# A change to a kernel

A Trainium2 kernel in Tile for eight cores. Each change is traced through the code before it is run; then its result is given, and at the end why.

## The inputs

From the reference program:

~~~python
D_MODEL = 1024
BATCH = 1
SEQ = 1024
DEPTH = 2
CTX_LEN = 256
GRID_W = 64
N_MIXERS = 2
EPS = 1e-6
N_MOD = 6
POOL_WINDOWS = (2, 4, 8, 16)
POOL_GROUPS = 4
POOL_GROUP_DIM = D_MODEL // POOL_GROUPS
MLSTM_HEADS = 8
MLSTM_V_DIM = D_MODEL // MLSTM_HEADS
MLSTM_QK_DIM = MLSTM_V_DIM // 2
MLSTM_QK_WIDTH = MLSTM_HEADS * MLSTM_QK_DIM
MLSTM_V_WIDTH = MLSTM_HEADS * MLSTM_V_DIM
MLSTM_IN_WIDTH = 2 * MLSTM_QK_WIDTH + 2 * MLSTM_V_WIDTH + 4 * MLSTM_HEADS
MLSTM_CHUNK = 64
D_FF = ((8 * D_MODEL // 3 + 255) // 256) * 256
CONV_K = 3
N_POOL_LAYERS = (DEPTH + 1) // 2
N_MLSTM_LAYERS = DEPTH // 2
kernel_name = 'hybrid_pool_mlstm_dit_block'
_drawn_inputs = setup_float32
def setup_float32(seed: int = 0) -> dict:
    key = jax.random.key(0)
    ks = jax.random.split(key, 20)
    nrm = jax.random.normal
    f32 = jnp.float32
    b_gate = jnp.concatenate([0.1 * nrm(ks[10], (N_MLSTM_LAYERS, 2 * MLSTM_HEADS), f32),
                              3.0 + 0.5 * nrm(ks[11], (N_MLSTM_LAYERS, 2 * MLSTM_HEADS), f32)], axis=-1)
    return {
        'x': nrm(ks[0], (BATCH, SEQ, D_MODEL), f32),
        'c': nrm(ks[1], (BATCH, D_MODEL), f32),
        'ctx': nrm(ks[2], (BATCH, CTX_LEN, D_MODEL), f32),
        'c_ctx': nrm(ks[3], (D_MODEL,), f32),
        'mod_w': nrm(ks[4], (DEPTH, D_MODEL, N_MOD * D_MODEL), f32) * D_MODEL ** -0.5,
        'mod_b': 0.02 * nrm(ks[5], (DEPTH, N_MOD * D_MODEL), f32),
        'norm_g': 1.0 + 0.05 * nrm(ks[6], (DEPTH, 4, D_MODEL), f32),
        'pool_w': nrm(ks[7], (N_POOL_LAYERS, POOL_GROUPS, POOL_GROUP_DIM, POOL_GROUP_DIM), f32) * POOL_GROUP_DIM ** -0.5,
        'pool_scale': 1.0 + 0.05 * nrm(ks[8], (N_POOL_LAYERS, D_MODEL), f32),
        'mlstm_w_in': nrm(ks[9], (N_MLSTM_LAYERS, D_MODEL, MLSTM_IN_WIDTH), f32) * D_MODEL ** -0.5,
        'mlstm_b_gate': b_gate,
        'mlstm_conv_w': nrm(ks[12], (N_MLSTM_LAYERS, CONV_K, CONV_K, 1, 2 * MLSTM_QK_WIDTH), f32) / CONV_K,
        'mlstm_conv_b': 0.02 * nrm(ks[13], (N_MLSTM_LAYERS, 2 * MLSTM_QK_WIDTH), f32),
        'mlstm_w_out': nrm(ks[14], (N_MLSTM_LAYERS, MLSTM_V_WIDTH, D_MODEL), f32) * MLSTM_V_WIDTH ** -0.5,
        'ffn_w_in': nrm(ks[15], (DEPTH, D_MODEL, 2 * D_FF), f32) * D_MODEL ** -0.5,
        'ffn_conv_w': nrm(ks[16], (DEPTH, CONV_K, CONV_K, 1, D_FF), f32) / CONV_K,
        'ffn_conv_b': 0.02 * nrm(ks[17], (DEPTH, D_FF), f32),
        'ffn_w_out': nrm(ks[18], (DEPTH, D_FF, D_MODEL), f32) * D_FF ** -0.5,
    }
def setup_float32(seed=0):
    import zlib
    import numpy as np
    out = dict(_drawn_inputs(seed))
    spreads = {}
    factors = {'ctx': 2.817, 'mlstm_conv_b': 5.006, 'ffn_conv_b': 5.22}
    for name, (base, spread) in spreads.items():
        noise = np.random.default_rng([zlib.crc32(name.encode()), seed]).standard_normal(out[name].shape)
        drawn = base * np.exp(spread * noise) if base else spread * noise
        out[name] = jnp.asarray(drawn.astype(out[name].dtype))
    for name, factor in factors.items():
        out[name] = (out[name] * factor).astype(out[name].dtype)
    return out
def setup_inputs():
    return {k: jnp.asarray(v).astype(jnp.bfloat16) for k, v in setup_float32(0).items()}
~~~

## The kernel

This version passes the check below. Parts that the changes do not touch are left out, as marked.

~~~python
import contextlib
import numpy as np
from concourse import mybir
import concourse.bass as bass
from concourse.replica_groups import get_cc_xor_peer_info
bf16 = mybir.dt.bfloat16
f32 = mybir.dt.float32
AF = mybir.ActivationFunctionType
ALU = mybir.AluOpType
GROUPS = [list(range(8))]
EPS = 1e-6
FW = (128, 128, 96)
FOFF = (0, 128, 256)
def input_shard_spec():
    s8 = ("core_a", "core_b", "hbm")
    return {
        "x": (None, s8, None),
        "mod_w": (None, None, s8),
        "mod_b": (None, s8),
        "ffn_conv_w": (None, None, None, None, s8),
        "ffn_conv_b": (None, s8),
    }
def _pool_matrix(n, win):
    pos = np.arange(n)
    lo = np.clip(pos - win // 2, 0, n)
    hi = np.clip(pos - win // 2 + win, 0, n)
    m = np.zeros((n, n), np.float32)
    for t in range(n):
        m[lo[t]:hi[t], t] = np.float32(1.0) / np.float32(hi[t] - lo[t])
        m[t, t] -= 1.0
    return m
# ... lines 32 to 70 left out
    trib = np.where(s[:, None] >= s[None, :], -1.0, 0.0)
    cf = np.concatenate([eye, edir, q, trif, trib], 1).astype(np.float32)
    return cb.astype(ml_dtypes.bfloat16), mc.astype(ml_dtypes.bfloat16), cf
def kernel(tc, ins, outs):
    nc = tc.nc
    with contextlib.ExitStack() as st:
        _body(tc, nc, ins, outs, st)
def _body(tc, nc, ins, outs, st):
# ... lines 79 to 81 left out
    psum = st.enter_context(tc.psum_pool(name="ps", bufs=8))
    ET = mybir.EngineType
    order = [None]
    def manual(*more):
        if order[0] is not None:
            order[0].__exit__(None, None, None)
        order[0] = tc.manual_schedule(engines={ET.PE, ET.Activation, ET.SP, *more})
        order[0].__enter__()
    st.callback(lambda: order[0].__exit__(None, None, None))
    manual()
    def T(shape, dt, name, tag=None):
        return pool.tile(shape, dt, name=name, tag=tag or name)
    def W(shape, dt, name):
        return (work1 if name in ("th", "zz", "sq", "yg", "rsl") else work).tile(shape, dt, name=name, tag=name)
    def PS(name="ps"):
        return psum.tile([128, 512], f32, name=name, tag="bank")
    def after(dma, inst):
        tc.add_manual_dep(
            dma.ins, inst.ins.name,
            mybir.DependencyInfo(mybir.DependencyClass.Sync, mybir.DependencyReason.DATA),
            reason="prefetch order")
    def coll(out, in_, stream=None, **kw):
        with tc.collective(replica_groups=GROUPS, shared_outs=[out], sems=1, stream=stream) as cc:
            (sem,) = cc.sems
            n = cc.remote_dma_broadcast_einops(out, in_, remote_sem=sem, **kw)
            cc.wait_inc(sem, n, acquire=[out])
    def coll_pieces(outs_, ins_, stream, **kw):
        with tc.collective(replica_groups=GROUPS, shared_outs=outs_, sems=len(outs_), stream=stream) as cc:
            n = [cc.remote_dma_broadcast_einops(o, i, remote_sem=sem, **kw)
                 for o, i, sem in zip(outs_, ins_, cc.sems)]
            for o, k, sem in zip(outs_, n, cc.sems):
                cc.wait_inc(sem, k, acquire=[o])
    mm = nc.tensor.matmul
    def warm(n):
        p = PS()
        for i in range(n):
            mm(p[:], lhsT=cb[:, 0:128], rhs=cb[:, 128:640], start=True, stop=True)
    act = nc.scalar.activation
    V = nc.vector
# ... lines 121 to 124 left out
    def table(name):
        nc.scalar.preload_act_table_set(name)
    EXPLN, SILU, EXPTANH = "natural_log_exp_and_others", "silu_and_others", "exp_and_others"
    RSQRT = "abs_reciprocal_sqrt_and_small"
# ... lines 129 to 163 left out
    identb = cb[:, 0:128]
# ... lines 165 to 168 left out
    identf = cf[:, 0:128]
# ... lines 170 to 174 left out
    wvog = T([128, 8, 260], bf16, "wvog")
# ... lines 176 to 183 left out
    for g in range(4):
        nc.sync.dma_start(out=bgate[:, g:g + 1],
                          in_=ins["mlstm_b_gate"][0:1, bass.ds(pid + 8 * g, 1)].to_broadcast([128, 1]))
    def load_mlstm(gate):
        ds = [nc.sync.dma_start(out=cb[:, 640:2048], in_=cb_d[:, 640:2048]),
              nc.sync.dma_start(out=cf[:], in_=cf_d[:, :]),
              nc.sync.dma_start(out=wqk[:, :, 0:64], in_=mwi[:, :, bass.ds(pid * 64, 64)]),
              nc.sync.dma_start(out=wqk[:, :, 64:128], in_=mwi[:, :, bass.ds(pid * 64 + 512, 64)]),
              nc.sync.dma_start(out=wvog[:, :, 0:128], in_=mwi[:, :, bass.ds(pid * 128 + 1024, 128)]),
              nc.sync.dma_start(out=wvog[:, :, 132:260], in_=mwi[:, :, bass.ds(pid * 128 + 2048, 128)])]
        for g in range(4):
            nc.sync.dma_start(out=wvog[:, :, 128 + g:129 + g], in_=mwi[:, :, bass.ds(pid + (3072 + 8 * g), 1)])
        for d in ds:
            after(d, gate)
# ... lines 198 to 201 left out
    one1 = T([1, 128], f32, "one1")
# ... lines 203 to 226 left out
    def mod_vectors(l):
        p = PS()
        for i in range(6):
            for k in range(8):
                mm(p[:, 2 * i:2 * i + 2], lhsT=modw[l][:, k, 128 * i:128 * i + 128], rhs=sT[:, k, :],
                   start=(k == 0), stop=(k == 7))
        mv = W([128, 6, 2], f32, "mv")
        V.tensor_tensor(mv[:], p[:, 0:12].rearrange("p (i v) -> p i v", v=2),
                        mbc[:, 6 * l:6 * l + 6].unsqueeze(2).to_broadcast([128, 6, 2]), op=ALU.add)
        coll(mods[l][:].rearrange("p j k v -> p (j k v)").rearrange("p (r f) -> p r f", r=8),
             mv[:].rearrange("p i v -> p (i v)"), stream="mod", repeat="R p f -> S p R f")
# ... lines 238 to 242 left out
    def G(l, j):
        return ng[:, (l * 4 + j) * 8:(l * 4 + j) * 8 + 8]
# ... lines 245 to 247 left out
    def mlstm_consts():
        for tap in range(9):
            nc.gpsimd.tensor_scalar(mdiag[:, tap, :], identb, mcol[:, tap:tap + 1], None, op0=ALU.mult)
        nc.gpsimd.tensor_copy(bg[:], bgate[:])
    fdc = T([128, 3, 3, 128], bf16, "fdc0", "fdc")
    def build_ctx_diag():
        for ft in range(3):
            for dx in range(3):
                nc.gpsimd.tensor_scalar(fdc[0:FW[ft], ft, dx, 0:FW[ft]], identb[0:FW[ft], 0:FW[ft]],
                                        fcw[0:FW[ft], ft, 3 + dx:4 + dx], None, op0=ALU.mult)
    NT = 160
    XT = T([128, 8, NT], f32, "XT")
    def rms_tok(src, n, name):
        junk = W([128, 8, 160], bf16, "sq")[:].rearrange("p k t -> p (k t)")[:, 0:1024]
        ss = T([128, 1], f32, name + "ss")
        act(junk[0:n], src[:], AF.Square, accum_out=ss[0:n])
        act(ss[0:n], ss[0:n], AF.Abs_reciprocal_sqrt, scale=1.0 / 1024, bias=epst[0:n])
        return ss
# ... lines 266 to 271 left out
    DTG = ((0, 1, 2), (3, 4, 5), (6, 7))
    def yview(p, n, nt):
        return p[:, 0:n * nt].rearrange("p (k t) -> p k t", t=nt)
# ... lines 275 to 290 left out
    def gvec(name, l, j, gj, one_plus):
        t = T([128, 8, 2], f32, name)
        gb = G(l, gj).unsqueeze(2).to_broadcast([128, 8, 2])
        if one_plus:
            gs1_inst.append(V.scalar_tensor_tensor(t[:], mods[l][:, j], 1.0, gb, op0=ALU.add, op1=ALU.mult))
        else:
            V.tensor_tensor(t[:], mods[l][:, j], gb, op=ALU.mult)
        return t
# ... lines 299 to 302 left out
    w0 = (nc.sync.dma_start(out=wg[0][:], in_=fwin[0][:, :, bass.ds(pid * 352 + 2816, 352)]),
          nc.sync.dma_start(out=wu[0][:], in_=fwin[0][:, :, bass.ds(pid * 352, 352)]))
# ... lines 305 to 328 left out
    def shift(l, j):
        t = T([128, 8, 2], bf16, "shb%d%d" % (l, j))
        V.tensor_copy(t[:], mods[l][:, j])
        return t
    def ffn_bias(l, sh=None):
        sh = sh or shift(l, 3)
        p = PS()
        for h, w in enumerate((wg[l], wu[l])):
            for ft in range(3):
                for k in range(8):
                    mm(p[0:FW[ft], 2 * (3 * h + ft):2 * (3 * h + ft) + 2], lhsT=w[:, k, FOFF[ft]:FOFF[ft] + FW[ft]],
                       rhs=sh[:, k, :], start=(k == 0), stop=(k == 7))
        t = T([128, 2, 3, 2], f32, "fb%d" % l)
        pv = p[:, 0:12].rearrange("p (h f v) -> p h f v", h=2, f=3)
        def store(copy=V.tensor_copy):
            copy(t[:, :, 0:2], pv[:, :, 0:2])
            copy(t[0:96, :, 2], pv[0:96, :, 2])
        return t, store
# ... lines 347 to 358 left out
    def rstd_from(pss, nt, name):
        r = W([128, nt], bf16, name)
        act(r[:], pss[:, 0:nt], AF.Abs_reciprocal_sqrt, scale=1.0 / 1024, bias=epst[:])
        return r
    PIECES = ((0,), (1,), (2, 3), (4, 5), (6, 7))
    class Chain:
        def __init__(self, br, nt, name, s3w=None, late=False):
            self.late = late
            self.br, self.nt, self.name, self.s3w = br, nt, name, s3w
            self.yb = W([128, 8, nt], bf16, "yg")
            self.sq = W([128, 8, nt], bf16, "sq")
            self.h = T([128, 8, nt], bf16, "h" + name, "us1")
            self.p3, self.p1, self.p2 = PS(), PS(), PS()
        def evac(self, gi, yv):
            dts = DTG[gi]
            n, s = len(dts), slice(dts[0], dts[-1] + 1)
            act(self.sq[:, s, :], yv[:, 0:n, :], AF.Square)
            if gi == 1 and self.late:
                self.yv1 = yv
                return
            if gi == 2 and self.late:
                self.copy(1, self.yv1)
            self.copy(gi, yv)
        def copy(self, gi, yv):
            dts, xgg = DTG[gi], self.br[3]
            n, s = len(dts), slice(dts[0], dts[-1] + 1)
            (V.tensor_copy if gi == 1 and not self.late else nc.scalar.copy)(self.yb[:, s, :], yv[:, 0:n, :])
            V.tensor_tensor(xgg[:, s, :], self.yb[:, s, :], xgg[:, s, :], op=ALU.mult)
            if gi == 0 or (gi == 1 and not self.late):
                self.scale(gi)
        def scale(self, gi):
            dts, ggs = DTG[gi], self.br[1]
            n, s = len(dts), slice(dts[0], dts[-1] + 1)
            for t0, t1, v in ((0, 128, 0), (128, self.nt, 1)):
                if t1 > t0:
                    V.tensor_tensor(self.h[:, s, t0:t1], self.yb[:, s, t0:t1],
                                    ggs[:, s, v:v + 1].to_broadcast([128, n, t1 - t0]), op=ALU.mult)
        def sums(self, gi):
            nt = self.nt
            for dt in DTG[gi]:
                w = onesb[:] if self.s3w is None else self.s3w[:, dt:dt + 1].to_broadcast([128, 128])
                mm(self.p3[:, 0:nt], lhsT=w, rhs=self.sq[:, dt, :], start=(dt == 0), stop=(dt == 7))
        def products(self, gi):
            gg, ggs, ggq, xgg, xgs = self.br
            nt = self.nt
            for dt in DTG[gi]:
                for t0, t1, v in ((0, 128, 0), (128, nt, 1)):
                    if t1 > t0:
                        mm(self.p2[:, t0:t1], lhsT=ggq[:, dt, v:v + 1].to_broadcast([128, 128]),
                           rhs=self.sq[:, dt, t0:t1], start=(dt == 0 and v == 0), stop=(dt == 7 and t1 == nt))
        def cross(self, gi):
            for dt in DTG[gi]:
                mm(self.p1[:, 0:self.nt], lhsT=onesb[:], rhs=self.br[3][:, dt, :], start=(dt == 0), stop=(dt == 7))
        def finish(self, fill):
# ... lines 413 to 427 left out
            def wide(r):
                return r[:].unsqueeze(1).to_broadcast([128, 2, nt])
# ... lines 430 to 440 left out
            hq = [pool.tile([128, 8, len(ks), nt], bf16, name="%s_%d" % (self.name, q), tag="hq%d" % q)
# ... lines 442 to 445 left out
            return [t[:, :, i, :] for t, ks in zip(hq, PIECES) for i in range(len(ks))]
        def update(self, q, add=True):
            gg, nt, yb, s = self.br[0], self.nt, self.yb, slice(2 * q, 2 * q + 2)
            for t0, t1, v in ((0, 128, 0), (128, nt, 1)):
                if t1 > t0:
                    V.tensor_tensor(yb[:, s, t0:t1], yb[:, s, t0:t1], gg[:, s, v:v + 1].to_broadcast([128, 2, t1 - t0]),
                                    op=ALU.mult)
            V.tensor_tensor(yb[:, s, :], yb[:, s, :], self.r1[:].unsqueeze(1).to_broadcast([128, 2, nt]), op=ALU.mult)
            if add:
                V.tensor_tensor(XT[:, s, 0:nt], XT[:, s, 0:nt], yb[:, s, :], op=ALU.add)
    def ffn_mid(l, hq, nt, fb, hooks):
        ctx = nt > 128
        aR = [pool.tile([128, 8, nt], bf16, name="aR%d_%d" % (l, ft), tag="aR%d" % ft) for ft in range(3)]
        aT = [pool.tile([128, 8, nt], bf16, name="aT%d_%d" % (l, ft), tag="aT%d" % ft) for ft in range(3)]
# ... lines 460 to 467 left out
        ACT_TAPS, DVE_TAPS = (1, 4, 7), (0, 2, 3, 5, 6, 8)
# ... lines 469 to 484 left out
        def store_g(ft, pp):
            fw = FW[ft]
            for hh in range(2):
                act(gpx[ft][0:fw, 1 + 8 * hh:9 + 8 * hh, 1:65],
                    pp[hh][0:fw, :].rearrange("p (r t) -> p r t", t=64), AF.Identity, bias=fb[0:fw, 0, ft, 0:1])
            if ctx:
                act(gpc[ft][0:fw, 1:257], pp[2][0:fw, 0:256], AF.Identity, bias=fb[0:fw, 0, ft, 1:2])
        def store_u(ft, pp):
            fw = FW[ft]
            for hh in range(2):
                act(us[ft][0:fw, 4 * hh:4 * hh + 4, 0:128], pp[hh][0:fw, :].rearrange("p (r t) -> p r t", t=128),
                    AF.Identity, bias=fb[0:fw, 1, ft, 0:1])
        def ctx_product(ft, pp):
            fw = FW[ft]
            if ctx:
                V.scalar_tensor_tensor(aT[ft][0:fw, :, 128:160], pp[2][0:fw, 0:256].rearrange("p (r t) -> p r t", t=32),
                                       fb[0:fw, 1, ft, 1:2], slc[ft][0:fw, :].rearrange("p (r t) -> p r t", t=32),
                                       op0=ALU.add, op1=ALU.mult)
        def conv_ctx(ft):
            if not ctx:
                return
            fw = FW[ft]
            pc = PS()
            for dx in range(3):
                mm(pc[0:fw, 0:256], lhsT=fdc[0:fw, ft, dx, 0:fw], rhs=gpc[ft][0:fw, dx:dx + 256],
                   start=(dx == 0), stop=(dx == 2))
            slc[ft] = T([128, 256], bf16, "slc%d" % ft)
            act(slc[ft][0:fw, :], pc[0:fw, 0:256], AF.Silu, bias=fcw[0:fw, ft, 18 + l:19 + l])
        def tap_args(ft, tap):
            fw, dy, dx = FW[ft], tap // 3, tap % 3
            return gpx[ft][0:fw, dy:dy + 16, dx:dx + 64], fcw[0:fw, ft, 9 * l + tap:9 * l + tap + 1]
        def act_taps(ft, which):
            for i in which:
                src, w = tap_args(ft, ACT_TAPS[i])
                act(pa[(3 * ft + i) % 4][0:FW[ft]], src, AF.Identity, scale=w)
        def conv_steps(ft):
            fw = FW[ft]
            a = acc[ft][0:fw]
            def prod(i):
                src, w = tap_args(ft, DVE_TAPS[i])
                V.tensor_scalar(a if i == 0 else pd[i % 3][0:fw], src, w, None, op0=ALU.mult)
            def add(p, sl=slice(0, 16)):
                V.tensor_tensor(a[:, sl], a[:, sl], p[0:fw, sl], op=ALU.add)
            prod(0)
# ... lines 529 to 540 left out
        def run(steps, n=99):
            for _ in range(n):
                next(steps, None)
        def silu(ft):
            fw = FW[ft]
            res = []
            for hh in range(2):
                sl = W([128, 512], bf16, "sl")[0:fw, :]
                act(sl.rearrange("p (r t) -> p r t", t=64), acc[ft][0:fw, 8 * hh:8 * hh + 8, :], AF.Silu,
                    bias=fcw[0:fw, ft, 18 + l:19 + l])
                res.append(sl)
            return res
        def finish(ft, sls):
            fw = FW[ft]
            for hh in range(2):
                rk = slice(4 * hh, 4 * hh + 4)
                V.tensor_tensor(aT[ft][0:fw, rk, 0:128], sls[hh].rearrange("p (r t) -> p r t", t=128),
                                us[ft][0:fw, rk, 0:128], op=ALU.mult)
            coll(aR[ft][0:fw], aT[ft][0:fw], stream="main", rearrange="R p S f -> S p R f")
# ... lines 560 to 567 left out
        c0, c1, c2 = conv_steps(0), conv_steps(1), conv_steps(2)
# ... lines 569 to 601 left out
    def load_wout(l, gate):
        w = pool.tile([128, 8, 3, 1024], bf16, name="wout%d" % l, tag="wout")
        src = ins["ffn_w_out"][l].rearrange("(r f) o -> f r o", f=352)
        for ft in range(3):
            for q in range(4):
                d = nc.sync.dma_start(out=w[0:FW[ft], 2 * q:2 * q + 2, ft, :],
                                      in_=src[FOFF[ft]:FOFF[ft] + FW[ft], 2 * q:2 * q + 2, :])
                if gate is not None:
                    after(d, gate)
        wout[l] = w
# ... lines 612 to 626 left out
        sl = slice(dts[0], dts[-1] + 1)
# ... lines 628 to 643 left out
    def fill0():
        pS = PS()
        for dt in range(8):
            mm(pS[:, 0:NT], lhsT=onesb[:], rhs=sqx[:, dt, :], start=(dt == 0), stop=(dt == 7))
        for ft in range(3):
            mm(pk[0:FW[ft], 32 * ft:32 * ft + 20], lhsT=fcr[:, FOFF[ft]:FOFF[ft] + FW[ft]], rhs=identb[0:20, 0:20],
               start=True, stop=True)
        mm(pk[:, 96:105], lhsT=mcr[:], rhs=identb[0:9, 0:9], start=True, stop=True)
        mm(pk[:, 112:113], lhsT=mcb[:], rhs=half1[:, 0:1], start=True, stop=True)
        fbs.append(ffn_bias(0, sh03))
        return pS
    hq = ch.finish(fill0)
# ... lines 656 to 668 left out
    def pre0(inst):
        for i in range(2):
            d = nc.sync.dma_start(out=modw[1][:, 4 * i:4 * i + 4, :], in_=mw_d[1][:, 4 * i:4 * i + 4, :])
            after(d, inst)
        load_wout(0, inst)
        load_mlstm(inst)
# ... lines 675 to 684 left out
    def shift_products():
        for vec in range(2):
            for k in range(8):
                mm(pvb[vec][:, 0:260], lhsT=sh[:, k, vec:vec + 1].to_broadcast([128, 128]), rhs=wvog[:, k, :],
                   start=(k == 0), stop=(k == 7))
        for k in range(8):
            mm(pqb[:, 0:2], lhsT=wqk[:, k, :], rhs=sh[:, k, :], start=(k == 0), stop=(k == 7))
    hq = ch.finish(shift_products)
    vb = T([128, 2, 260], f32, "vb")
# ... lines 694 to 701 left out
    wg[1] = T([128, 8, 352], bf16, "wg1", "wg")
    def load_late(gate):
        ds = [nc.sync.dma_start(out=wg[1][:], in_=fwin[1][:, :, bass.ds(pid * 352 + 2816, 352)]),
              nc.sync.dma_start(out=wu[1][:], in_=fwin[1][:, :, bass.ds(pid * 352, 352)])]
        ds += [nc.sync.dma_start(out=mwo[:, 4 * i:4 * i + 4, :],
                                 in_=ins["mlstm_w_out"][0].rearrange("(k p) o -> p k o", p=128)[:, 4 * i:4 * i + 4, :])
               for i in range(2)]
        for d in ds:
            after(d, gate)
        load_wout(1, gate)
    GL = T([128, 256], f32, "GL")
    nc.gpsimd.memset(GL[:], 0.0)
    GLb = T([128, 2, 256], bf16, "GLb")
    trib = T([128, 2, 2, 128], bf16, "trib", "xt")
    for d in range(2):
        for w in range(2):
            nc.gpsimd.tensor_copy(trib[:, d, w, :], tri[d])
    qs = T([128, 2, 1024], bf16, "qs")
    v1 = T([128, 10, 129], bf16, "v1", "cw")
    cmx = T([42, 128], f32, "cmx")
    nc.gpsimd.memset(cmx[:], 0.0)
    ends = T([42, 2], f32, "ends")
    nc.gpsimd.memset(ends[:], 0.0)
    nrl = T([42, 1], f32, "nrl")
    nc.gpsimd.memset(nrl[:], 0.0)
    at = T([128, 128], bf16, "at")
    nc.gpsimd.memset(at[:], 0.0)
    nrb = T([128, 2, 128], bf16, "nrb")
    nc.gpsimd.memset(nrb[:], 0.0)
    mrow = T([1, 64], f32, "mrow")
    nc.gpsimd.memset(mrow[:], 0.0)
    so = T([128, 8, 128], f32, "so", "aR0")
    hctx = T([128, 8, 8, 32], bf16, "hctx", "aR1")
    warm(7)
    manual(ET.DVE)
    V.memset(qs[64:128, 0, :], 0.0)
    V.memset(qs[0:64, 1, :], 0.0)
    V.memset(v1[:, :, 128:129], 1.0)
    pqk = [PS(), PS(), PS()]
    VT = ((2, 3, 4), (5, 6, 7), (8, 9), (0, 1))
    pvt = [PS() for _ in VT]
    for ks in PIECES:
        for k in ks:
            for hh in range(2):
                mm(pqk[hh][:].rearrange("p (r t) -> p r t", t=128), lhsT=wqk[:, k, :],
                   rhs=hq[k][:, 4 * hh:4 * hh + 4, 0:128], start=(k == 0), stop=(k == 7))
            mm(pqk[2][:, 0:256].rearrange("p (r t) -> p r t", t=32), lhsT=wqk[:, k, :],
               rhs=hq[k][:, :, 128:160], start=(k == 0), stop=(k == 7))
            nc.scalar.copy(hctx[:, k], hq[k][:, :, 128:160])
        if ks[-1] % 2:
            ch.update(ks[-1] // 2)
        for p, tiles in zip(pvt, VT):
            for j, i in enumerate(tiles):
                for k in ks:
                    lh = hctx[:, k, 4 * i:4 * i + 4, :].rearrange("p r t -> p (r t)") if i < 2 else hq[k][:, i - 2, 0:128]
                    ginst = mm(p[:, 132 * j:132 * j + 132], lhsT=lh, rhs=wvog[:, k, 0:132],
                               start=(k == 0 and j == 0), stop=(k == 7 and j == len(tiles) - 1))
    load_late(ginst)
    V.tensor_tensor(vb[:, :, 128:132], vb[:, :, 128:132], bg[:].unsqueeze(1).to_broadcast([128, 2, 4]), op=ALU.add)
    gg2 = gvec("gg2_1", 1, 5, 3, False)
    ggs = T([128, 2, 8], bf16, "ggs")
    V.tensor_copy(ggs[:, 0, :], gg2[:, :, 0])
    V.tensor_tensor(ggs[:, 1, :], gg2[:, :, 0], ggs[:, 0, :], op=ALU.subtract)
    NX = 128
    br = branch("_m", gg1, gs2, NX, ("fdc", "aT1"), (range(8),))
    mgx, mgc = gpx[0], gpc[0]
    act(mgc[:, 1:257], pqk[2][:, 0:256], AF.Identity, bias=qb[:, 1:2])
    for hh in range(2):
        act(mgx[:, 1 + 8 * hh:9 + 8 * hh, 1:65], pqk[hh][:].rearrange("p (r t) -> p r t", t=64), AF.Identity,
            bias=qb[:, 0:1])
    def vview(b):
        n = len(VT[b])
        return n, pvt[b][:, 0:132 * n].rearrange("p (j f) -> p j f", f=132), vb[:, 1 if b == 3 else 0]
    gcol = T([128, 10, 4], f32, "gcol")
    for b, tiles in enumerate(VT):
        n, pv, bias = vview(b)
        V.tensor_tensor(gcol[:, tiles[0]:tiles[-1] + 1, :], pv[:, :, 128:132],
                        bias[:, 128:132].unsqueeze(1).to_broadcast([128, n, 4]), op=ALU.add)
    gp = gcol[:].rearrange("p i (w d) -> p w d i", w=2)
    lfr = T([128, 2, 10], f32, "lfr")
# ... lines 782 to 785 left out
    V.scalar_tensor_tensor(lsa[:], lfr[:], -1.0, lfr[:], op0=ALU.mult, op1=ALU.max)
    act(lsa[:], lsa[:], AF.Exp, scale=-1.0)
    act(lsa[:], lsa[:], AF.Ln, bias=1.0)
    table(EXPTANH)
    V.tensor_copy(GL[:, 0:10], gp[:, 0, 0, :])
    V.tensor_copy(GL[:, 32:34], gp[:, 0, 1, 1::-1])
    V.tensor_copy(GL[:, 34:42], gp[:, 0, 1, 9:1:-1])
    V.scalar_tensor_tensor(GL[:, 64:256].rearrange("p (d x) -> p d x", x=96)[:, :, 0:10], lfr[:], 0.0, lsa[:],
                           op0=ALU.min, op1=ALU.subtract)
    V.tensor_copy(GLb[:, 0, :], GL[:])
    V.tensor_tensor(GLb[:, 1, :], GL[:], GLb[:, 0, :], op=ALU.subtract)
    for b, tiles in enumerate(VT):
        n, pv, bias = vview(b)
        V.tensor_tensor(v1[:, tiles[0]:tiles[-1] + 1, 0:128], pv[:, :, 0:128],
                        bias[:, 0:128].unsqueeze(1).to_broadcast([128, n, 128]), op=ALU.add)
    def token_proj(tiles, col, dest, bias):
        p = PS()
        n = len(tiles)
        pv = p[:, 0:128 * n].rearrange("p (c f) -> p c f", c=n)
        for c, i in enumerate(tiles):
            for k in range(8):
                if i < 2:
                    lh = hctx[:, k, 4 * i:4 * i + 4, :].rearrange("p r t -> p (r t)")
                else:
                    lh = hq[k][:, i - 2, 0:128]
                mm(pv[:, c, :], lhsT=lh, rhs=wvog[:, k, col:col + 128], start=(k == 0), stop=(k == 7))
        return lambda: V.tensor_tensor(dest, pv, bias.to_broadcast([128, n, 128]), op=ALU.add)
    def o_proj(tiles):
        return token_proj(tiles, 132, so[:, tiles[0] - 2:tiles[-1] - 1, :], vb[:, 0:1, 132:260])
    qk = T([128, 1280], bf16, "qk", "aT2")
    def conv_qk(out, n, taps, src, mid=None):
        p = PS()
        for j, tap in enumerate(taps):
            if mid is not None and j == 4:
                mid()
            o, s = src(p, tap)
            mm(o, lhsT=mdiag[:, tap, :], rhs=s, start=(j == 0), stop=False)
        mm(p[:, 0:n], lhsT=mcb[:], rhs=half1[:, 0:n], start=False, stop=True)
        th = W([128, 512], f32, "th")
        act(th[:, 0:n], p[:, 0:n], AF.Tanh)
        return lambda: V.scalar_tensor_tensor(out, th[:, 0:n], 1.0, p[:, 0:n], op0=ALU.add, op1=ALU.mult)
    def conv_x(hh, mid=None):
        return conv_qk(qk[:, 256 + 512 * hh:768 + 512 * hh], 512, range(9), lambda p, tap: (
            p[:].rearrange("p (r t) -> p r t", t=64),
            mgx[:, 8 * hh + tap // 3:8 * hh + tap // 3 + 8, tap % 3:tap % 3 + 64]), mid)
    thc = conv_qk(qk[:, 0:256], 256, (3, 4, 5), lambda p, tap: (p[:, 0:256], mgc[:, tap - 3:tap + 253]))
    pA = PS()
    for d in range(2):
        for part in range(2):
            mm(pA[0:42, 0:256], lhsT=GLb[:, part, 64 + 64 * d:106 + 64 * d], rhs=trib[:, d].rearrange("p w t -> p (w t)"),
               start=(d == 0 and part == 0), stop=False)
    for part in range(2):
        mm(pA[0:42, 0:128], lhsT=GLb[:, part, 0:42], rhs=identb, start=False, stop=(part == 1))
    F, B = slice(0, 10), slice(32, 42)
    u = T([42, 128], f32, "u")
    V.tensor_copy(u[:], pA[0:42, 0:128])
    V.tensor_tensor_scan(out=cmx[F, :], data0=u[F, :], data1=u[F, :], initial=-3e38, op0=ALU.max, op1=ALU.max)
    V.tensor_tensor_scan(out=cmx[B, ::-1], data0=u[B, ::-1], data1=u[B, ::-1], initial=-3e38, op0=ALU.max, op1=ALU.max)
    for sl, col in ((F, 127), (B, 0)):
        V.tensor_copy(ends[sl, 0:1], pA[sl, 128 + col:129 + col])
        V.tensor_copy(ends[sl, 1:2], cmx[sl, col:col + 1])
    thc()
    thl = conv_x(0)
    pB = PS()
    for w in range(2):
        mm(pB[0:1, 64 * w:64 * w + 42], lhsT=ends[:, w:w + 1], rhs=identf[0:42, 0:42], start=True, stop=True)
    crow = T([1, 42], f32, "crow")
    V.tensor_copy(crow[:], pB[0:1, 64:106])
    for d in range(2):
        V.tensor_tensor_scan(out=mrow[:, 32 * d + 1:32 * d + 11], data0=crow[:, 32 * d:32 * d + 10],
                             data1=pB[0:1, 32 * d:32 * d + 10], initial=0.0, op0=ALU.max, op1=ALU.subtract)
    thl()
    pC = PS()
    thh = conv_x(1, lambda: mm(pC[0:42, 0:1], lhsT=mrow[:, 0:42], rhs=one1[:, 0:1], start=True, stop=True))
    mp = T([42, 1], f32, "mp")
    V.tensor_copy(mp[:], pC[0:42, 0:1])
    nr = T([42, 128], f32, "nr")
    V.tensor_scalar(nr[:], cmx[:], mp[:], -1.0, op0=ALU.max, op1=ALU.mult)
    V.tensor_copy(nrl[F], nr[F, 127:128])
    V.tensor_copy(nrl[B], nr[B, 0:1])
    emt = T([42, 128], f32, "emt")
    V.tensor_tensor(emt[:], nr[:], pA[0:42, 128:256], op=ALU.add)
    wend = T([42, 128], f32, "wend")
    act(wend[:], u[:], AF.Exp, bias=nrl[:])
    act(emt[:], emt[:], AF.Exp)
    acol = T([42, 1], f32, "acol")
    act(acol[:], nrl[:], AF.Exp, bias=mp[:])
    act(at[0:42, :], nr[:], AF.Exp, bias=mp[:])
    aq = T([42, 10], f32, "aq")
    thh()
    V.tensor_scalar(aq[:], Qsel[0:42, :], acol[:], None, op0=ALU.mult)
    kq = T([128, 1024], bf16, "kq")
    kw = T([128, 2, 10, 64], bf16, "kw")
    def kq_half(hh):
        p = PS()
        mm(p[:], lhsT=swap, rhs=qk[:, 256 + 512 * hh:768 + 512 * hh], start=True, stop=True)
        nc.scalar.copy(kq[:, 512 * hh:512 * hh + 512], p[:])
    def k_turn(lo, hi):
        p = PS()
        for i in range(lo, hi):
            mm(p[:, 64 * (i - lo):64 * (i - lo) + 64], lhsT=qk[64:128, 128 * i:128 * i + 128], rhs=swap[64:128, 0:64],
               start=True, stop=True)
        def weigh(a, b):
            for d in range(2):
                top = 64 + (43 if a > 1 else 33) - a
                wv = tcol[:, 64 + a:64 + b] if d == 0 else tcol[:, top:top - (b - a):-1]
                V.tensor_tensor(kw[:, d, a:b, :], p[:, 64 * (a - lo):64 * (b - lo)].rearrange("p (i k) -> p i k", k=64),
                                wv.unsqueeze(2).to_broadcast([128, b - a, 64]), op=ALU.mult)
        return weigh
    wlo = k_turn(0, 6)
    kq_half(0)
    pD = PS()
    for w, t in enumerate((u, wend, emt)):
        mm(pD[:, 64 * w:64 * w + 42], lhsT=t[:], rhs=identf[0:42, 0:42], start=True, stop=True)
    mm(pD[:, 192:202], lhsT=edir[0:42, :], rhs=aq[:], start=True, stop=True)
    whi = k_turn(6, 10)
    kq_half(1)
    tcol = T([128, 202], f32, "tcol")
    V.tensor_copy(tcol[:, 64:106], pD[:, 64:106])
    wlo(0, 2)
    wlo(2, 6)
    whi(6, 10)
    V.tensor_copy(tcol[:, 192:202], pD[:, 192:202])
    V.tensor_copy(tcol[:, 0:42], pD[:, 0:42])
    V.tensor_copy(tcol[:, 128:170], pD[:, 128:170])
    ast = tcol[:, 192:202]
    V.tensor_copy(nrb[0:42, 0, :], nr[:])
    V.tensor_tensor(nrb[0:42, 1, :], nr[:], nrb[0:42, 0, :], op=ALU.subtract)
    def row(d, c):
        return 2 + c if d == 0 else 41 - c
    dw = T([128, 2, 8, 128], bf16, "dw", "aR2")
    sw = T([128, 2, 8, 128], bf16, "sw", "aT0")
    def dweights(hh, d):
        p = PS()
        mm(p[:].rearrange("p (c t) -> p c t", c=4), lhsT=identb, rhs=masks[d].unsqueeze(1).to_broadcast([128, 4, 128]),
           start=True, stop=False)
        for c4 in range(4):
            rw = row(d, 4 * hh + c4)
            for part in range(2):
                mm(p[:, 128 * c4:128 * c4 + 128], lhsT=identb[:, rw:rw + 1].to_broadcast([128, 128]), rhs=nrb[:, part, :],
                   start=False, stop=(c4 == 3 and part == 1))
        for c4 in range(4):
            c = 4 * hh + c4
            act(dw[:, d, c, :], p[:, 128 * c4:128 * c4 + 128], AF.Exp, bias=tcol[:, row(d, c):row(d, c) + 1])
    def scores(hh):
        p = PS()
        for c4 in range(4):
            c = 4 * hh + c4
            mm(p[:, 128 * c4:128 * c4 + 128], lhsT=kq[0:64, 128 * c:128 * c + 128],
               rhs=qk[0:64, 256 + 128 * c:384 + 128 * c], start=True, stop=True)
        def weigh():
            for d in range(2):
                V.tensor_tensor(sw[:, d, 4 * hh:4 * hh + 4, :], dw[:, d, 4 * hh:4 * hh + 4, :],
                                p[:].rearrange("p (c t) -> p c t", t=128), op=ALU.mult)
        return weigh
    seqb = [1, 0, 9, 8, 7, 6, 5, 4, 3, 2]
    def qscaled(hh):
        p = PS()
        for c in range(4):
            mm(p[:, 128 * c:128 * c + 128], lhsT=E2[:, 128 * (4 * hh + c):128 * (4 * hh + c) + 128], rhs=at[:],
               start=True, stop=True)
        sl = slice(512 * hh, 512 * hh + 512)
        nc.scalar.copy(atb[:, sl], p[:])
        nc.gpsimd.tensor_tensor(qs[0:64, 0, sl], atb[0:64, sl], qk[0:64, 256 + 512 * hh:768 + 512 * hh], op=ALU.mult)
        nc.gpsimd.tensor_tensor(qs[64:128, 1, sl], atb[64:128, sl], kq[64:128, sl], op=ALU.mult)
    Cb = T([128, 8, 129], bf16, "Cb")
    atb = T([128, 1024], bf16, "atb", "us1")
    qscaled(0)
    pst = [PS() for _ in range(3)]
    for j in range(9):
        o = pst[j // 3][:, 129 * (j % 3):129 * (j % 3) + 129]
        mm(o[0:64], lhsT=kw[:, 0, j, :], rhs=v1[:, j, :], start=True, stop=True)
        lastg = mm(o[64:128], lhsT=kw[:, 1, seqb[j], :], rhs=v1[:, seqb[j], :], start=True, stop=True)
    qscaled(1)
    w0 = scores(0)
    dweights(0, 0)
    dweights(0, 1)
    Call = T([128, 8, 129], f32, "Call", "poolw")
    V.tensor_copy(Call[:, 0, :], pst[0][:, 0:129])
    for j in range(1, 9):
        V.scalar_tensor_tensor(Call[:, j % 8, :], Call[:, j - 1, :], ast[:, j:j + 1],
                               pst[j // 3][:, 129 * (j % 3):129 * (j % 3) + 129], op0=ALU.mult, op1=ALU.add)
    nc.scalar.copy(Cb[:, 0:3, :], Call[:, 1:4, :])
    nc.scalar.copy(Cb[:, 3:7, :], Call[:, 4:8, :])
    nc.scalar.copy(Cb[:, 7, :], Call[:, 0, :])
    hsT = T([128, 8, 128], bf16, "hsT", "h")
    hsA = T([128, 8, 128], bf16, "hsA", "kw")
    def outputs(cs):
        res = []
        for c in cs:
            p = PS()
            for d in range(2):
                o = p[:, 129 * d:129 * d + 129]
                mm(o, lhsT=sw[:, d, c, :], rhs=v1[:, 2 + c, :], start=True, stop=False)
                jj = c if d == 0 else 7 - c
                mm(o, lhsT=qs[:, d, 128 * c:128 * c + 128], rhs=Cb[:, jj, :], start=False, stop=True)
            res.append(p)
        return res
    def normalise(cs, ps):
        den = W([128, 4, 2], f32, "den")
        for i in range(4):
            act(den[:, i, :], ps[i][:, 128:258:129], AF.Abs)
        t0 = W([128, 4, 128], f32, "t0")
        for i in range(4):
            nc.scalar.copy(t0[:, i, :], ps[i][:, 0:128])
        return den, t0
    def gate(cs):
        s = slice(cs[0], cs[0] + 4)
        act(so[:, s, :], so[:, s, :], AF.Tanh, scale=0.5)
        nc.gpsimd.tensor_scalar(so[:, s, :], so[:, s, :], 0.5, 0.5, op0=ALU.mult, op1=ALU.add)
    def combine(cs, ps, den, t0):
        for i, c in enumerate(cs):
            V.tensor_tensor(den[:, i, :], den[:, i, :], tcol[:, 130 + c:170 - c:39 - 2 * c], op=ALU.max)
        rec = W([128, 4, 2], f32, "rec")
        V.reciprocal(rec[:], den[:])
        V.tensor_tensor(rec[:, :, 1], rec[:, :, 1], den[:, :, 0], op=ALU.mult)
        hs = hsA[:, cs[0]:cs[0] + 4, :]
        for i in range(4):
            V.scalar_tensor_tensor(t0[:, i, :], ps[i][:, 129:257], rec[:, i, 1:2], t0[:, i, :],
                                   op0=ALU.mult, op1=ALU.add)
        for i, c in enumerate(cs):
            V.scalar_tensor_tensor(hs[:, i, :], t0[:, i, :], rec[:, i, 0:1], so[:, c, :], op0=ALU.mult, op1=ALU.mult)
        return hs
    def turn(cs, hs):
        for h in range(2):
            p2 = PS()
            for i in range(2):
                mm(p2[:, 128 * i:128 * i + 128], lhsT=hs[:, 2 * h + i, :], rhs=identb, start=True, stop=True)
            c0 = cs[2 * h]
            nc.scalar.copy(hsT[:, c0:c0 + 2, :], p2[:, 0:256].rearrange("p (c t) -> p c t", t=128))
    lo, hi = (0, 1, 2, 3), (4, 5, 6, 7)
    olo = o_proj((2, 3, 4, 5))
    w0()
    olo()
    plo = outputs(lo)
    nlo = normalise(lo, plo)
    gate(lo)
    dweights(1, 0)
    dweights(1, 1)
    w1 = scores(1)
    hlo = combine(lo, plo, *nlo)
    ohi = o_proj((6, 7, 8, 9))
    w1()
    ohi()
    pxt = [PS(), PS()]
    def xt_turn(a, b):
        for dt in range(a, b):
            mm(pxt[dt // 4][:, 128 * (dt % 4):128 * (dt % 4) + 128], lhsT=XT[:, dt, 0:128], rhs=identf,
               start=(dt % 4 == 0), stop=False)
    xt_turn(0, 2)
    phi = outputs(hi)
    nhi = normalise(hi, phi)
    gate(hi)
    turn(lo, hlo)
    fb, fb_store = ffn_bias(1)
    xt_turn(2, 6)
    hhi = combine(hi, phi, *nhi)
    fb_store()
    turn(hi, hhi)
    pg = [PS(), PS()]
    for hh in range(2):
        for i in range(4):
            for part in range(2):
                mm(pg[hh][:, 128 * i:128 * i + 128], lhsT=ggs[:, part, 4 * hh + i:4 * hh + i + 1].to_broadcast([128, 128]),
                   rhs=identb, start=(part == 0), stop=(part == 1))
    ggb = T([128, 1024], f32, "ggb", "kq")
    for hh in range(2):
# ... lines 1053 to 1058 left out
    ch = Chain(br, NX, "hq2")
    for gi, dts in enumerate(DTG):
        p = PS()
        v = yview(p, 3, NX)
        for i, dt in enumerate(dts):
            for R in range(8):
                mm(v[:, i, :], lhsT=mwo[:, R, dt * 128:dt * 128 + 128], rhs=hsR[:, R, :], start=(R == 0), stop=(R == 7))
        ch.evac(gi, v)
    hq = ch.finish(lambda: warm(4))
    table(SILU)
    for q in range(4):
        ch.update(q, add=False)
    xtok = T([128, 1024], f32, "xtok", "kw")
    def turn_y(inst):
        for dt in range(8):
            mm(pxt[dt // 4][:, 128 * (dt % 4):128 * (dt % 4) + 128], lhsT=ch.yb[:, dt, :], rhs=identb,
               start=False, stop=(dt % 4 == 3))
    def store_x():
        for hh in range(2):
            nc.scalar.copy(xtok[:, 512 * hh:512 * hh + 512], pxt[hh][:])
# ... lines 1079 to 1083 left out
    COLS = ((0, 512), (512, 256), (768, 256))
# ... lines 1085 to 1087 left out
        for p, (c0, n) in zip(pd, COLS):
# ... lines 1089 to 1094 left out
    for i, (p, (c0, n)) in enumerate(zip(pd, COLS)):
# ... lines 1096 to 1104 left out
        sl = slice(256 * q, 256 * q + 256)
# ... lines 1106 to 1122 left out
    for hh in range(2):
# ... lines 1124 to 1127 left out
~~~

## The check

Each version is built for the chip and then run in the instruction-level simulator with its race detector on. The run must end, and the outputs must be finite and agree with the reference within bounds. A version can fail by a data race, a semaphore race, a deadlock, NaN or inf, wrong values, a read of memory that it has not written, or a refusal by the build. The simulator fills memory that was never written with NaN and refuses most reads of bytes that still belong to an earlier tile. Tile gives a tile its slot at its first write; tiles of one tag take their slots in the order in which the code first writes them, while other ready work may be reordered; a deadlock over slots is found when the kernel is built.

## Change 1, to the kernel above

~~~diff
--- before.py
+++ after.py
@@ -726,7 +726,7 @@
     nc.gpsimd.memset(nrl[:], 0.0)
     at = T([128, 128], bf16, "at")
     nc.gpsimd.memset(at[:], 0.0)
-    nrb = T([128, 2, 128], bf16, "nrb")
+    nrb = T([128, 4, 128], bf16, "nrb")
     nc.gpsimd.memset(nrb[:], 0.0)
     mrow = T([1, 64], f32, "mrow")
     nc.gpsimd.memset(mrow[:], 0.0)
@@ -794,48 +794,56 @@
                            op0=ALU.min, op1=ALU.subtract)
     V.tensor_copy(GLb[:, 0, :], GL[:])
     V.tensor_tensor(GLb[:, 1, :], GL[:], GLb[:, 0, :], op=ALU.subtract)
-    for b, tiles in enumerate(VT):
+    def store_v(b):
         n, pv, bias = vview(b)
+        tiles = VT[b]
         V.tensor_tensor(v1[:, tiles[0]:tiles[-1] + 1, 0:128], pv[:, :, 0:128],
                         bias[:, 0:128].unsqueeze(1).to_broadcast([128, n, 128]), op=ALU.add)
-    def token_proj(tiles, col, dest, bias):
+    vbo = T([128, 128], bf16, "vbo")
+    V.tensor_copy(vbo[:], vb[:, 0, 132:260])
+    def o_proj(c0):
         p = PS()
-        n = len(tiles)
-        pv = p[:, 0:128 * n].rearrange("p (c f) -> p c f", c=n)
-        for c, i in enumerate(tiles):
-            for k in range(8):
-                if i < 2:
-                    lh = hctx[:, k, 4 * i:4 * i + 4, :].rearrange("p r t -> p (r t)")
-                else:
-                    lh = hq[k][:, i - 2, 0:128]
-                mm(pv[:, c, :], lhsT=lh, rhs=wvog[:, k, col:col + 128], start=(k == 0), stop=(k == 7))
-        return lambda: V.tensor_tensor(dest, pv, bias.to_broadcast([128, n, 128]), op=ALU.add)
-    def o_proj(tiles):
-        return token_proj(tiles, 132, so[:, tiles[0] - 2:tiles[-1] - 1, :], vb[:, 0:1, 132:260])
+        pv = p[:].rearrange("p (c f) -> p c f", c=4)
+        def part(cs, last):
+            for c in cs:
+                for k in range(8):
+                    mm(pv[:, c, :], lhsT=hq[k][:, c0 + c, 0:128], rhs=wvog[:, k, 132:260],
+                       start=(c == 0 and k == 0), stop=False)
+            if last:
+                mm(pv, lhsT=identb, rhs=vbo[:].unsqueeze(1).to_broadcast([128, 4, 128]), start=False, stop=True)
+        def gate():
+            sl = slice(c0, c0 + 4)
+            act(so[:, sl, :], pv, AF.Tanh, scale=0.5)
+            nc.gpsimd.tensor_scalar(so[:, sl, :], so[:, sl, :], 0.5, 0.5, op0=ALU.mult, op1=ALU.add)
+        return part, gate
     qk = T([128, 1280], bf16, "qk", "aT2")
-    def conv_qk(out, n, taps, src, mid=None):
+    def conv_qk(out, n, taps, src, buf, mid=None, at=4):
         p = PS()
         for j, tap in enumerate(taps):
-            if mid is not None and j == 4:
+            if mid is not None and j == at:
                 mid()
             o, s = src(p, tap)
             mm(o, lhsT=mdiag[:, tap, :], rhs=s, start=(j == 0), stop=False)
         mm(p[:, 0:n], lhsT=mcb[:], rhs=half1[:, 0:n], start=False, stop=True)
-        th = W([128, 512], f32, "th")
+        th = W([128, n], f32, buf)
         act(th[:, 0:n], p[:, 0:n], AF.Tanh)
         return lambda: V.scalar_tensor_tensor(out, th[:, 0:n], 1.0, p[:, 0:n], op0=ALU.add, op1=ALU.mult)
-    def conv_x(hh, mid=None):
+    def conv_x(hh, mid, at):
         return conv_qk(qk[:, 256 + 512 * hh:768 + 512 * hh], 512, range(9), lambda p, tap: (
             p[:].rearrange("p (r t) -> p r t", t=64),
-            mgx[:, 8 * hh + tap // 3:8 * hh + tap // 3 + 8, tap % 3:tap % 3 + 64]), mid)
-    thc = conv_qk(qk[:, 0:256], 256, (3, 4, 5), lambda p, tap: (p[:, 0:256], mgc[:, tap - 3:tap + 253]))
-    pA = PS()
-    for d in range(2):
+            mgx[:, 8 * hh + tap // 3:8 * hh + tap // 3 + 8, tap % 3:tap % 3 + 64]), ("yg", "th")[hh], mid, at)
+    thc = conv_qk(qk[:, 0:256], 256, (3, 4, 5), lambda p, tap: (p[:, 0:256], mgc[:, tap - 3:tap + 253]), "sq")
+    pA, pB, pC = PS(), PS(), PS()
+    def decay_sums():
+        for d in range(2):
+            for part in range(2):
+                mm(pA[0:42, 0:256], lhsT=GLb[:, part, 64 + 64 * d:106 + 64 * d],
+                   rhs=trib[:, d].rearrange("p w t -> p (w t)"), start=(d == 0 and part == 0), stop=False)
         for part in range(2):
-            mm(pA[0:42, 0:256], lhsT=GLb[:, part, 64 + 64 * d:106 + 64 * d], rhs=trib[:, d].rearrange("p w t -> p (w t)"),
-               start=(d == 0 and part == 0), stop=False)
-    for part in range(2):
-        mm(pA[0:42, 0:128], lhsT=GLb[:, part, 0:42], rhs=identb, start=False, stop=(part == 1))
+            mm(pA[0:42, 0:128], lhsT=GLb[:, part, 0:42], rhs=identb, start=False, stop=(part == 1))
+    thl = conv_x(0, decay_sums, 6)
+    store_v(0)
+    store_v(1)
     F, B = slice(0, 10), slice(32, 42)
     u = T([42, 128], f32, "u")
     V.tensor_copy(u[:], pA[0:42, 0:128])
@@ -844,19 +852,20 @@
     for sl, col in ((F, 127), (B, 0)):
         V.tensor_copy(ends[sl, 0:1], pA[sl, 128 + col:129 + col])
         V.tensor_copy(ends[sl, 1:2], cmx[sl, col:col + 1])
+    def turn_ends():
+        for w in range(2):
+            mm(pB[0:1, 64 * w:64 * w + 42], lhsT=ends[:, w:w + 1], rhs=identf[0:42, 0:42], start=True, stop=True)
+    thh = conv_x(1, turn_ends, 6)
+    thl()
     thc()
-    thl = conv_x(0)
-    pB = PS()
-    for w in range(2):
-        mm(pB[0:1, 64 * w:64 * w + 42], lhsT=ends[:, w:w + 1], rhs=identf[0:42, 0:42], start=True, stop=True)
     crow = T([1, 42], f32, "crow")
     V.tensor_copy(crow[:], pB[0:1, 64:106])
     for d in range(2):
         V.tensor_tensor_scan(out=mrow[:, 32 * d + 1:32 * d + 11], data0=crow[:, 32 * d:32 * d + 10],
                              data1=pB[0:1, 32 * d:32 * d + 10], initial=0.0, op0=ALU.max, op1=ALU.subtract)
-    thl()
-    pC = PS()
-    thh = conv_x(1, lambda: mm(pC[0:42, 0:1], lhsT=mrow[:, 0:42], rhs=one1[:, 0:1], start=True, stop=True))
+    mm(pC[0:42, 0:1], lhsT=mrow[:, 0:42], rhs=one1[:, 0:1], start=True, stop=True)
+    store_v(2)
+    store_v(3)
     mp = T([42, 1], f32, "mp")
     V.tensor_copy(mp[:], pC[0:42, 0:1])
     nr = T([42, 128], f32, "nr")
@@ -874,6 +883,9 @@
     aq = T([42, 10], f32, "aq")
     thh()
     V.tensor_scalar(aq[:], Qsel[0:42, :], acol[:], None, op0=ALU.mult)
+    for i, t in enumerate((nr, u)):
+        V.tensor_copy(nrb[0:42, 2 * i, :], t[:])
+        V.tensor_tensor(nrb[0:42, 2 * i + 1, :], t[:], nrb[0:42, 2 * i, :], op=ALU.subtract)
     kq = T([128, 1024], bf16, "kq")
     kw = T([128, 2, 10, 64], bf16, "kw")
     def kq_half(hh):
@@ -892,8 +904,10 @@
                 V.tensor_tensor(kw[:, d, a:b, :], p[:, 64 * (a - lo):64 * (b - lo)].rearrange("p (i k) -> p i k", k=64),
                                 wv.unsqueeze(2).to_broadcast([128, b - a, 64]), op=ALU.mult)
         return weigh
+    olo, glo = o_proj(0)
     wlo = k_turn(0, 6)
     kq_half(0)
+    olo((0, 1), False)
     pD = PS()
     for w, t in enumerate((u, wend, emt)):
         mm(pD[:, 64 * w:64 * w + 42], lhsT=t[:], rhs=identf[0:42, 0:42], start=True, stop=True)
@@ -905,12 +919,8 @@
     wlo(0, 2)
     wlo(2, 6)
     whi(6, 10)
-    V.tensor_copy(tcol[:, 192:202], pD[:, 192:202])
-    V.tensor_copy(tcol[:, 0:42], pD[:, 0:42])
-    V.tensor_copy(tcol[:, 128:170], pD[:, 128:170])
+    V.tensor_copy(tcol[:, 128:202], pD[:, 128:202])
     ast = tcol[:, 192:202]
-    V.tensor_copy(nrb[0:42, 0, :], nr[:])
-    V.tensor_tensor(nrb[0:42, 1, :], nr[:], nrb[0:42, 0, :], op=ALU.subtract)
     def row(d, c):
         return 2 + c if d == 0 else 41 - c
     dw = T([128, 2, 8, 128], bf16, "dw", "aR2")
@@ -923,10 +933,12 @@
             rw = row(d, 4 * hh + c4)
             for part in range(2):
                 mm(p[:, 128 * c4:128 * c4 + 128], lhsT=identb[:, rw:rw + 1].to_broadcast([128, 128]), rhs=nrb[:, part, :],
-                   start=False, stop=(c4 == 3 and part == 1))
-        for c4 in range(4):
-            c = 4 * hh + c4
-            act(dw[:, d, c, :], p[:, 128 * c4:128 * c4 + 128], AF.Exp, bias=tcol[:, row(d, c):row(d, c) + 1])
+                   start=False, stop=False)
+        sel = identb[:, row(d, 4 * hh):row(d, 4 * hh) + 4] if d == 0 else identb[:, row(d, 4 * hh):row(d, 4 * hh) - 4:-1]
+        for part in range(2):
+            mm(p[:].rearrange("p (c t) -> p c t", c=4), lhsT=nrb[:, 2 + part, :],
+               rhs=sel.unsqueeze(2).to_broadcast([128, 4, 128]), start=False, stop=(part == 1))
+        act(dw[:, d, 4 * hh:4 * hh + 4, :], p[:].rearrange("p (c t) -> p c t", c=4), AF.Exp)
     def scores(hh):
         p = PS()
         for c4 in range(4):
@@ -950,21 +962,28 @@
         nc.gpsimd.tensor_tensor(qs[64:128, 1, sl], atb[64:128, sl], kq[64:128, sl], op=ALU.mult)
     Cb = T([128, 8, 129], bf16, "Cb")
     atb = T([128, 1024], bf16, "atb", "us1")
+    dweights(0, 0)
+    dweights(0, 1)
     qscaled(0)
+    olo((2, 3), True)
+    glo()
     pst = [PS() for _ in range(3)]
     for j in range(9):
         o = pst[j // 3][:, 129 * (j % 3):129 * (j % 3) + 129]
         mm(o[0:64], lhsT=kw[:, 0, j, :], rhs=v1[:, j, :], start=True, stop=True)
-        lastg = mm(o[64:128], lhsT=kw[:, 1, seqb[j], :], rhs=v1[:, seqb[j], :], start=True, stop=True)
+        mm(o[64:128], lhsT=kw[:, 1, seqb[j], :], rhs=v1[:, seqb[j], :], start=True, stop=True)
+    w0 = scores(0)
     qscaled(1)
-    w0 = scores(0)
-    dweights(0, 0)
-    dweights(0, 1)
     Call = T([128, 8, 129], f32, "Call", "poolw")
     V.tensor_copy(Call[:, 0, :], pst[0][:, 0:129])
     for j in range(1, 9):
         V.scalar_tensor_tensor(Call[:, j % 8, :], Call[:, j - 1, :], ast[:, j:j + 1],
                                pst[j // 3][:, 129 * (j % 3):129 * (j % 3) + 129], op0=ALU.mult, op1=ALU.add)
+    dweights(1, 0)
+    dweights(1, 1)
+    w1 = scores(1)
+    ohi, ghi = o_proj(4)
+    ohi(range(4), True)
     nc.scalar.copy(Cb[:, 0:3, :], Call[:, 1:4, :])
     nc.scalar.copy(Cb[:, 3:7, :], Call[:, 4:8, :])
     nc.scalar.copy(Cb[:, 7, :], Call[:, 0, :])
@@ -989,10 +1008,6 @@
         for i in range(4):
             nc.scalar.copy(t0[:, i, :], ps[i][:, 0:128])
         return den, t0
-    def gate(cs):
-        s = slice(cs[0], cs[0] + 4)
-        act(so[:, s, :], so[:, s, :], AF.Tanh, scale=0.5)
-        nc.gpsimd.tensor_scalar(so[:, s, :], so[:, s, :], 0.5, 0.5, op0=ALU.mult, op1=ALU.add)
     def combine(cs, ps, den, t0):
         for i, c in enumerate(cs):
             V.tensor_tensor(den[:, i, :], den[:, i, :], tcol[:, 130 + c:170 - c:39 - 2 * c], op=ALU.max)
@@ -1014,28 +1029,20 @@
             c0 = cs[2 * h]
             nc.scalar.copy(hsT[:, c0:c0 + 2, :], p2[:, 0:256].rearrange("p (c t) -> p c t", t=128))
     lo, hi = (0, 1, 2, 3), (4, 5, 6, 7)
-    olo = o_proj((2, 3, 4, 5))
     w0()
-    olo()
+    w1()
     plo = outputs(lo)
     nlo = normalise(lo, plo)
-    gate(lo)
-    dweights(1, 0)
-    dweights(1, 1)
-    w1 = scores(1)
     hlo = combine(lo, plo, *nlo)
-    ohi = o_proj((6, 7, 8, 9))
-    w1()
-    ohi()
+    phi = outputs(hi)
+    nhi = normalise(hi, phi)
+    ghi()
     pxt = [PS(), PS()]
     def xt_turn(a, b):
         for dt in range(a, b):
             mm(pxt[dt // 4][:, 128 * (dt % 4):128 * (dt % 4) + 128], lhsT=XT[:, dt, 0:128], rhs=identf,
                start=(dt % 4 == 0), stop=False)
     xt_turn(0, 2)
-    phi = outputs(hi)
-    nhi = normalise(hi, phi)
-    gate(hi)
     turn(lo, hlo)
     fb, fb_store = ffn_bias(1)
     xt_turn(2, 6)
~~~

### Trace

1. Hunks in order.
   - `nrb` grows from `[128, 2, 128]` to `[128, 4, 128]` bf16, 512 more bytes per partition, still fully memset.
   - The v1 stores become `store_v(b)`, and `vbo` (256 bytes) is new.
   - `o_proj` becomes one bank per four tokens tiles, with the bias added by a matmul and the gate read from PSUM.
   - `conv_qk` takes its scratch from tags `sq`, `yg` and `th`. `pA`, `pB` and `pC` are named early; their matmuls move inside convolutions.
   - `turn_ends`, `thl()`, `thc()` and the `pC` matmul are reordered; `store_v(2)` and `store_v(3)` follow the scans.
   - `nrb` is now filled from `nr` and `u`, earlier. `olo` is split around `k_turn` and `qscaled`.
   - Three copies from `pD` into `tcol` become one over columns 128 to 201.
   - `dweights` adds `u` by matmul and uses one Exp. Its calls, and `scores`, move up.
   - The old `gate` goes, `lastg` loses its binding, `phi` moves ahead of `xt_turn(0, 2)`, and `ghi()` follows.

2. Banks at the convolutions: does an eight-bank pool lock up? Seven banks hold `pqk` and `pvt`. The Activation reads into `mgc` and `mgx` release the three `pqk` banks. First writes on PE then run: conv of `thc`, conv of `thl`, `pA` at j=6, conv of `thh`, `pB` at j=6, `pC`. Four `pvt` banks plus the first four make eight. `pB` therefore needs a release, which `store_v(0)` gives; that Vector instruction reads only `pvt[0]` and `vb`, and precedes the `u` copy. `pC` can take the bank of `pvt[1]`. `store_v(2)` needs nothing from a later bank. No cycle arises here.

3. Data flow in that region: does `decay_sums` get its operands? `GLb` is written by Vector before `vbo`, and `trib` by GpSimd long before. `turn_ends` reads `ends` after the four copies per `V.tensor_copy(ends[sl, 0:1], ...)`, which are traced before `conv_x(1, ...)`. `pC` reads `mrow` after the scans. Interleaving into an open accumulation is harmless, since each target is another bank.

4. Scratch tags: can `yg` still hold the old chain? A 512-column f32 tile is 2048 bytes against 8*160*2 = 2560 for the old `yb`; the `sq` request is 1024 bytes. The last use of the old `yb` is `ch.update(3)` in the PIECES loop, on Vector, before these writes. The old `sq` is read by the chain's sums and products. The new `Chain(br, NX, "hq2")` first writes both later. Body of `finish` is partly left out, but it belongs to the earlier chain.

5. `o_proj`: does one start per bank accumulate correctly? For `olo`, c=0, k=0 has `start=True` and clears the bank's bits; c=0, k=1..7 add. c=1, k=0 finds clear bits and overwrites, as the Trainium skill's PSUM page states for a matmul without the first flag. After other banks' work, c=2 and c=3 do the same. Then identity times broadcast `vbo` adds `vbo[p, f]` to all four blocks. `vbo` was copied from `vb[:, 0, 132:260]`, the same slice used before. `lhsT=hq[k][:, c0 + c, 0:128]` equals the old `i - 2` with i=2+c. The gate computes tanh of half the value, then 0.5x+0.5: unchanged algebra.

6. `nrb`: rows 0 to 41 of blocks 0 and 1 hold the high and low parts of `nr`, blocks 2 and 3 those of `u`. Rows 42 to 127 are zero from the memset. Both sources are complete 42-row tiles. The residual of a bf16 pair is about 2^-17 relative, small inside an exponent.

7. `dweights`: are the index and orientation of `u` right? The output row m, column (c, t) receives the sum over q of `nrb[q, 2 + part, m] * sel[q, c]`, so u[row, m]. The old bias was `tcol[m, row]`, its transpose. For d=0, hh=0, `sel` is columns 2 to 5; for d=1, hh=0 it is 41:37:-1, giving 41, 40, 39, 38; for hh=1 it is 37, 36, 35, 34. These match `row(d, c)`. The mask matmul started the bank over all 512 columns, so every later add lands on written data. A step of -1 stays inside the partition row.

8. The merged copy: is every column read also written? `V.tensor_copy(tcol[:, 128:202], pD[:, 128:202])` reads 74 columns. Writers of `pD`: w=0 gives 0:42, w=1 gives 64:106, w=2 gives 128:170, all from `mm(pD[:, 64 * w:64 * w + 42], ...)`. The last is `mm(pD[:, 192:202], ...)`. Columns 170 to 191 have no writer: 22 columns on all 128 partitions. The replaced lines read 192:202, 0:42 and 128:170 separately and skipped this gap. `start=True` does not fill it, because per the Trainium skill's PSUM page only bits are cleared and unwritten bytes keep old data. The bank is recycled, so those bytes belong to an earlier tile, or were never written.

9. Does any later use matter to this? `combine` reads columns 130+c and 169-c, and `ast` reads 192:202, so the gap never reaches arithmetic. The check nevertheless tests the read itself. The copy runs unconditionally, on every schedule. The dropped copy of `tcol[:, 0:42]` has no remaining visible reader, since the Exp bias is gone.

10. Later banks: is there a build-time deadlock ahead of that read? `wlo`, `kq0`, `olo`, `pD`, `whi` and `kq1` are six; the Activation copies release the kq ones, and Vector releases the others. `glo()` releases `olo` before `pst`. Next, `pst` takes three, with `w0`, `w1` and `ohi` held besides short `qscaled` and `dweights` banks; the `Call` chain releases `pst` independently. `plo` plus `ohi` plus `phi` is nine, so the last `phi` tile waits for `combine(lo)`, which precedes it on Vector and needs only earlier work. Afterwards `ghi()` frees `ohi`, leaving `phi` four, `pxt` two, `ffn_bias` one and one for `turn`, with Activation copies freeing the latter. No cycle appears.

11. Remaining items. `qs` and `atb` keep their writers, and `w0()`, `w1()` still precede `outputs`, so `sw` is ready. Space grows by 768 bytes; the total cannot be formed from the printed lines. Any other use of `lastg` would lie in omitted lines and is not guessed at.

12. Weighing: the arithmetic, the accumulation flags and the bank order close. The one fault found is the read of `pD[:, 170:192]`, certain on every schedule and independent of values. The forecast is a refused read of bytes that this tile never wrote, before any output comparison.

Verdict before the run: it reads memory that it has not written, or goes out of bounds (chance of passing: 7 in 100).

### Result

The version read memory that it had not written, or went out of bounds.

~~~text
concourse.bass_interp.WorkerFailure: Worker process crashed during simulation: 1 (exit code 1), 2 (exit code 1), 3 (exit code 1), 4 (exit code 1), 5 (exit code 1), 6 (exit code 1), 7 (exit code 1), 8 (exit code 1)
Worker 1 raised RuntimeError: Attempt to read data for psum tensor ps_1674 (id: 69) accessed memory that's potentially conflicting with
- ps_1374 (line 97, id: 58)
(The other workers' errors are in this exception's `raised`, and on stderr.)
~~~

## Trying a fix

Step 8 found it: `ps_1674` is likely `pD`, whose columns 170 to 191 have no writer, and `ps_1374` the bank's earlier tile. One copy needs a span without a gap, so the `edir` product moves to 170:180, which keeps the merged copy instead of splitting it.

~~~diff
--- before.py
+++ after.py
@@ -912,5 +912,5 @@
     for w, t in enumerate((u, wend, emt)):
         mm(pD[:, 64 * w:64 * w + 42], lhsT=t[:], rhs=identf[0:42, 0:42], start=True, stop=True)
-    mm(pD[:, 192:202], lhsT=edir[0:42, :], rhs=aq[:], start=True, stop=True)
+    mm(pD[:, 170:180], lhsT=edir[0:42, :], rhs=aq[:], start=True, stop=True)
     whi = k_turn(6, 10)
     kq_half(1)
@@ -920,6 +920,6 @@
     wlo(2, 6)
     whi(6, 10)
-    V.tensor_copy(tcol[:, 128:202], pD[:, 128:202])
-    ast = tcol[:, 192:202]
+    V.tensor_copy(tcol[:, 128:180], pD[:, 128:180])
+    ast = tcol[:, 170:180]
     def row(d, c):
         return 2 + c if d == 0 else 41 - c
~~~

The copy now reads 128:180, with 42 columns from `emt` and 10 from the `edir` product, all on 128 partitions. `combine` reads at most column 169, so its values stay. No bank or byte is added. The remaining risks are a left-out reader of `tcol[:, 192:202]` or `tcol[:, 0:42]`, and a race or wrong values that the stopped run hid. The other printed PSUM reads cover written columns, so a pass is expected. Chance of passing: 85 in 100.

The patched version passed the check.

The pass confirms that the fault lay in the copy out of `pD`, so `ps_1674` is `pD`. The patch cures the read: no column of the copied span lacks a writer. It gives up nothing of the change, since one merged copy remains, and adds no order. Two copies that skip the gap are another place to mend. The pass is this check's; the patched version was not run on a chip.

## Why change 1 failed

The deciding rule is the check's: most reads of bytes that still belong to an earlier tile are refused, this copy's among them, whether or not the values are used. Before the change, separate copies of 192:202, 0:42 and 128:170 protected these lines.

From the code, only the checker objects: the stale values land in `tcol` columns 170 to 191, and no printed line of the failing version takes them (chip: not run).

The trace in hindsight. The forecast was right, by the true cause. Step 8 decided it, and step 9 rightly kept the gap out of the arithmetic.

Step 1 says of `pA`, `pB` and `pC` that "their matmuls move inside convolutions". That is false for `pC`: its matmul was inside `conv_x(1, lambda: mm(pC[0:42, 0:1], ...))` before, and the change issues it alone after the scans.

Step 10 has one false phrase: of the six banks it says "Vector releases the others". The bank of `olo` is released by Activation, through `act(so[:, sl, :], pv, AF.Tanh, scale=0.5)`; only those of `wlo`, `pD` and `whi` are released by Vector.

Step 4 rested partly on the left-out body of `finish`, and step 11 set `lastg` aside as left out. The patched version passes with only the place of the `edir` product, the copy's span and `ast` altered, which settles for this check the doubts about bank order, scratch tags, accumulation flags and the `u` orientation. No second fault showed.

To carry over. When several copies out of one PSUM tile are merged into one wider slice, list the columns that each matmul writes and subtract them from the slice: a gap that nobody uses later is still a read of bytes that this tile never wrote, and the check refuses it where they belong to an earlier tile.
